# A change to a kernel

A Trainium2 kernel in Tile. Each change is traced through the code before it is run; then its result is given, and at the end why.

## The inputs

From the reference program:

~~~python
D_MODEL = 1024
BATCH = 1
SEQ = 256
DEPTH = 4
DEC_BATCH = 8
DEC_SEQ = 4
PAST_LEN = 2048
PAGE_SIZE = 128
N_MIXERS = 3
N_RET = (DEPTH + 2) // 3
N_SSD = (DEPTH + 1) // 3
N_GDN = DEPTH // 3
RET_HEADS = 4
RET_DK = D_MODEL // RET_HEADS
RET_DV = 2 * RET_DK
RET_QK = RET_HEADS * RET_DK
RET_V = RET_HEADS * RET_DV
RET_IN = 2 * RET_QK + 2 * RET_V
ROPE_BASE = 10000.0
SSD_INNER = 2 * D_MODEL
SSD_HEADDIM = 64
SSD_HEADS = SSD_INNER // SSD_HEADDIM
SSD_GROUPS = 8
SSD_STATE = 128
SSD_CONV_DIM = SSD_INNER + 2 * SSD_GROUPS * SSD_STATE
SSD_IN = SSD_INNER + SSD_CONV_DIM + SSD_HEADS
SSD_NORM_GROUP = SSD_INNER // SSD_GROUPS
GDN_KH = 8
GDN_VH = 16
GDN_DK = 128
GDN_DV = 128
GDN_KD = GDN_KH * GDN_DK
GDN_V = GDN_VH * GDN_DV
GDN_CONV_DIM = 2 * GDN_KD + GDN_V
GDN_IN = GDN_CONV_DIM + GDN_V + 2 * GDN_VH
CONV_W = 4
D_FF = 4 * D_MODEL
CHUNK = 64
RMS_EPS = 1e-6
kernel_name = "hybrid_retention_ssd_gdn_decoder_step"
~~~

The reference program's inputs, by name, type and shape:

~~~text
x_prompt: float32 [1, 256, 1024]
x_sample: float32 [8, 4, 1024]
state_ret: float32 [2, 8, 4, 256, 512]
state_ssd: float32 [1, 8, 32, 64, 128]
state_ssd_conv: float32 [1, 8, 3, 4096]
state_gdn: float32 [1, 8, 16, 128, 128]
state_gdn_conv: float32 [1, 8, 3, 4096]
norm_mix: float32 [4, 1024]
norm_mlp: float32 [4, 1024]
norm_final: float32 [1024]
ret_w_in: float32 [2, 1024, 6144]
ret_w_out: float32 [2, 2048, 1024]
ssd_w_in: float32 [1, 1024, 6176]
ssd_conv_w: float32 [1, 4, 4096]
ssd_conv_b: float32 [1, 4096]
ssd_dt_bias: float32 [1, 32]
ssd_a_log: float32 [1, 32]
ssd_d: float32 [1, 32]
ssd_norm: float32 [1, 2048]
ssd_w_out: float32 [1, 2048, 1024]
gdn_w_in: float32 [1, 1024, 6176]
gdn_conv_w: float32 [1, 4, 4096]
gdn_dt_bias: float32 [1, 16]
gdn_a_log: float32 [1, 16]
gdn_norm: float32 [1, 128]
gdn_w_out: float32 [1, 2048, 1024]
mlp_w_up: float32 [4, 1024, 4096]
mlp_w_down: float32 [4, 4096, 1024]
~~~

## The kernel

This version passes the check below. Parts that the changes do not touch are left out, as marked.

~~~python
import itertools
import numpy as np
from contextlib import ExitStack, nullcontext
import concourse.bass as bass
import concourse.tile as tile
from concourse import mybir
F32 = mybir.dt.float32
F32R = mybir.dt.float32r
I32 = mybir.dt.int32
AF = mybir.ActivationFunctionType
ALU = mybir.AluOpType
PSUM = bass.MemoryType.PSUM
D = 1024
SEQ = 256
DB, DS = 8, 4
NS = DB * DS
T = SEQ + NS
# ... lines 18 to 25 left out
RET_H, SSD_H, GDN_H = 4, 32, 16
# ... lines 27 to 29 left out
def make_consts():
# ... lines 31 to 42 left out
    dm = np.zeros((RET_H, 128, 416))
# ... lines 44 to 47 left out
        same = (ub[:, None] == ub[None, :]) & (ut[None, :] >= ut[:, None])
# ... lines 49 to 65 left out
    sel = np.zeros((128, 2))
# ... lines 67 to 85 left out
    s4 = sj & (jx[:, None] == jx[None, :])
# ... lines 87 to 93 left out
    lms = [s4 & (jt[:, None] // (2 * n) == jt[None, :] // (2 * n)) & ((jt // n % 2)[:, None] == 1) & ((jt // n % 2)[None, :] == 0)
           for n in (1, 2)]
    c["gdn_lms"] = np.stack(lms, axis=1).astype(f)
    same = jx[:, None] == ub[None, :]
    c["gdn_m4"] = np.stack([same & (jt[:, None] <= ut[None, :]), same & (ut[None, :] < jt[:, None])], axis=1).astype(f)
    u1 = np.zeros((128, 2, 128), f)
# ... lines 100 to 104 left out
def run(gen):
    for _ in gen:
        pass
class K:
    def __init__(self, ctx, tc, I, O, C, layers):
        self.tc, self.nc, self.I, self.O, self.C = tc, tc.nc, I, O, C
# ... lines 111 to 114 left out
        E = ctx.enter_context
        self.const = E(tc.tile_pool(name="const", bufs=1))
        self.xp = E(tc.tile_pool(name="xp", bufs=1))
        self.raw = E(tc.tile_pool(name="raw", bufs=2))
        self.wsp = E(tc.tile_pool(name="wsp", bufs=4))
# ... lines 120 to 123 left out
        def cload(name, shape=None, src=None):
            a = I[name] if src is None else src
            t = self.const.tile(list(a.shape) if shape is None else shape, F32, name="c_" + name)
            nc.sync.dma_start(t, a)
            return t
# ... lines 129 to 136 left out
        nc, I = self.nc, self.I
# ... lines 138 to 144 left out
        ps = self.ps("pv")
# ... lines 146 to 152 left out
    def ps(self, name, tag="m"):
        return self.psm.tile([128, 512], F32, name=name, tag=tag, bufs=2 if tag == "s" else 3)
# ... lines 155 to 158 left out
    def dense(self, xh, xl, w, evac, pre=None):
        nc, tc = self.nc, self.tc
        n, kt = w.shape[1], len(xh)
        cw = 2048 // kt
        sw = 1024 // kt
        for c0 in range(0, n, cw):
            cn = min(cw, n - c0)
            if pre is None:
                raw = self.raw.tile([128, kt, cn], F32, name="raw", tag="raw")
                with self.tc.high_priority(HP):
                    step = cn if self.started or c0 else sw
                    for s0 in range(0, cn, step):
                        nc.sync.dma_start(raw[:, :, s0:s0 + step],
                                          w[:, c0 + s0:c0 + s0 + step].rearrange("(k p) n -> p k n", p=128))
            else:
                raw = pre
            for s0 in range(0, cn, sw):
                sn = min(sw, cn - s0)
                hs, ls = [], []
                for kh in range(0, kt, kt // 2):
                    wh = self.wsp.tile([128, kt // 2, sn], F32R, name="wh", tag="wh")
                    wl = self.wsp.tile([128, kt // 2, sn], F32R, name="wl", tag="wl")
                    src = raw[:, kh:kh + kt // 2, s0:s0 + sn]
                    with self.tc.high_priority(HP):
                        nc.scalar.copy(wh, src)
                        first = self.hold.pop(0) if self.hold else None
                        with tc.issue_after(first.ins) if first else nullcontext():
                            nc.vector.tensor_tensor(out=wl, in0=src, in1=wh, op=ALU.subtract)
                    hs += [wh[:, k] for k in range(kt // 2)]
                    ls += [wl[:, k] for k in range(kt // 2)]
                for o in range(0, sn, 128):
                    os = slice(o, min(o + 128, sn))
                    self.ahead -= 1
                    if 0 <= self.ahead < 2:
                        ps = self.ps("psd", "s")[:, 0:T]
                    else:
                        ps = self.psd.tile([128, T], F32, name="psd", tag="d")
                    po = ps[:os.stop - o]
                    for k in range(kt):
                        nc.tensor.matmul(po, lhsT=hs[k][:, os], rhs=xh[k], start=(k == 0), stop=False)
                        nc.tensor.matmul(po, lhsT=hs[k][:, os], rhs=xl[k], start=False, stop=False)
                        self.last_mm = nc.tensor.matmul(po, lhsT=ls[k][:, os], rhs=xh[k], start=False,
                                                        stop=(k == kt - 1))
                    evac((c0 + s0 + o) // 128, ps)
                    yield kt * 3 * 0.124
# ... lines 204 to 223 left out
    def split(self, src, hi, lo):
        nc = self.nc
        nc.scalar.copy(hi, src)
        nc.vector.tensor_tensor(out=lo, in0=src, in1=hi, op=ALU.subtract)
    def rsqrt(self, ms, rows=slice(0, 128)):
        n = ms.shape[1]
        y = self.tmp.tile([128, 10], F32, name="rs_y", tag="rs_y", bufs=4)[:, 0:n]
        self.nc.gpsimd.tensor_tensor(out=y[rows], in0=ms[rows], in1=self.mhalf[rows].broadcast_to([rows.stop - rows.start, n]),
                                     op=ALU.pow)
        return y
    def norm_apply(self, rb):
        nc, nx = self.nc, self.nx
        for k in range(KT):
# ... lines 237 to 239 left out
            h = self.xp.tile([128, T], F32R, name=f"xh{k}", tag=f"xh{k}")
            l = self.xp.tile([128, T], F32R, name=f"xl{k}", tag=f"xl{k}")
            nc.scalar.activation(h, t, AF.Copy, scale=g)
# ... lines 243 to 247 left out
    def norm_add(self, k):
# ... lines 249 to 252 left out
        if k == KT - 1:
            sq = self.tf288("sq")
            nc.scalar.activation(sq, x, AF.Square)
            nc.vector.tensor_tensor(out=acc, in0=acc, in1=sq, op=ALU.add)
        if nx["g0"] < 64:
            h = self.xp.tile([128, T], F32R, name=f"xh{k}", tag=f"xh{k}")
            l = self.xp.tile([128, T], F32R, name=f"xl{k}", tag=f"xl{k}")
            nc.scalar.activation(h, x, AF.Copy, scale=g)
# ... lines 261 to 263 left out
        else:
            h = self.xp.tile([128, T], F32, name=f"xg{k}", tag=f"xh{k}")
            l = None
            if k < KT - 1:
                nc.scalar.activation(h, x, AF.Copy, scale=g)
            else:
                nc.vector.tensor_scalar(out=h, in0=x, scalar1=g, scalar2=None, op0=ALU.mult)
        nx["h"].append(h)
        nx["l"].append(l)
# ... lines 273 to 275 left out
        elif k < KT - 1:
            sq = self.tf288("sq")
            nc.scalar.activation(sq, x, AF.Square)
            nc.gpsimd.tensor_tensor(out=acc, in0=acc, in1=sq, op=ALU.add)
    def tok_rstd(self, acc, n, eps=EPS):
        nc = self.nc
        m = 3 * len(acc)
        ps = self.ps("ps_st", "s")
# ... lines 284 to 288 left out
        nc.vector.tensor_scalar(out=ms, in0=ps[:, 0:m], scalar1=1.0 / n, scalar2=eps, op0=ALU.mult, op1=ALU.add)
        return self.rsqrt(ms)
    def bcast(self, r, c):
        nc = self.nc
        ps = self.ps("ps_bc", "s")
        for g, (lo, hi) in enumerate(((0, 128), (128, 256), (256, 288))):
            rhs = self.ident if g < 2 else self.ident[:, 96:128]
            nc.tensor.matmul(ps[:, lo:hi], lhsT=r[:, 3 * c + g:3 * c + g + 1].broadcast_to([128, 128]), rhs=rhs,
                             start=True, stop=True)
        return ps
    def norm_finish(self):
        nc = self.nc
        r = self.tok_rstd([self.nx["acc"]], D)
        ps = self.bcast(r, 0)
        rb = self.xp.tile([128, T], F32, name="rb", tag="rb", bufs=2)
        nc.scalar.copy(rb, ps[:, 0:T])
        return rb
    def mixer(self, li):
        kind, j, i = self.layers[li]
        ctx = ExitStack()
        gen = (self.retention, self.ssd, self.gdn)[kind](ctx, j, i)
        next(gen)
        return ctx, gen
# ... lines 312 to 317 stand in the diff
            with tc.high_priority(1000):
                for h in range(2):
                    hs = slice(h * D // 2, (h + 1) * D // 2)
                    nc.sync.dma_start(xt[:, :, hs], I["x_prompt"][0].rearrange("(a p) d -> p a d", p=128)[:, :, hs])
                v = self.t128("norm_tok")[:32]
# ... lines 323 to 325 left out
                ps = self.ps("pv")
# ... lines 327 to 329 left out
            for k in range(KT):
                ps = self.ps("ps_x")
                ks = slice(k * 128, (k + 1) * 128)
# ... lines 333 to 339 left out
        next(cur[1])
        next(cur[1])
        for li in range(len(self.layers)):
            ctx, gen = cur
            run(gen)
# ... lines 345 to 350 left out
            with tc.tile_pool(name=f"mlp{i}", bufs=2) as mp:
                self.mlp(mp, i, 64 if last else self.layers[li + 1][2] * 8, None if last else cur[1])
        r = self.tok_rstd([self.nx["acc"]], D)
        with tc.tile_pool(name="fin", bufs=1) as fp:
# ... lines 355 to 357 left out
            for hlf in range(2):
                hs = slice(hlf * 512, (hlf + 1) * 512)
                for g, (lo, n) in enumerate(((0, 128), (128, 128), (256, 32))):
# ... lines 361 to 371 left out
                    else:
                        nc.scalar.activation(y[:n, g, hs], ps[:n, 0:512], AF.Copy, scale=sc[:n])
                nc.sync.dma_start(O["y_prompt"][0].rearrange("(a p) d -> p a d", p=128)[:, :, hs], y[:, 0:2, hs])
            for t in range(DS):
                nc.scalar.dma_start(O["y_sample"][:, t, :], y[t * DB:(t + 1) * DB, 2])
    def act_tiles(self):
        h = [self.actp.tile([128, T], F32R, name=f"ah{k}", tag=f"ah{k}") for k in range(KT)]
        l = [self.actp.tile([128, T], F32R, name=f"al{k}", tag=f"al{k}") for k in range(KT)]
        return h, l
    def add_out(self, k, ps):
        self.nc.vector.tensor_tensor(out=self.x[k], in0=self.x[k], in1=ps, op=ALU.add)
    def mlp(self, mp, i, nxt, consts):
        nc, I = self.nc, self.I
# ... lines 385 to 390 stand in the diff
                v = mp.tile([128, T], F32, name="v", tag="v")
                a = mp.tile([128, T], F32, name="a", tag="a")
                nc.scalar.activation(v, ps, AF.Relu)
# ... lines 394 to 400 stand in the diff
                nc.vector.tensor_tensor(out=rb2, in0=rb, in1=rb, op=ALU.mult)
            if q in (0, 2) and consts:
                next(consts)
            if q == 3:
                self.norm_start(nxt)
            def down(o, ps):
                t = self.t288("dn")
                nc.vector.tensor_tensor(out=t, in0=ps, in1=rb2, op=ALU.mult)
                e = nc.vector if q == 3 and o >= KT - 2 else nc.gpsimd
# ... lines 410 to 416 stand in the diff
    def w_out(self, w, m, act, i):
        if m == 3:
            self.norm_start(32 + i * 8)
        def ev(o, ps):
            self.add_out(o, ps)
            if m == 3:
                self.norm_add(o)
        yield from self.dense(act[0], act[1], w[m * 512:(m + 1) * 512, :], ev)
    def units(self, proj, chain, gate, fin, w, i, side=None):
# ... lines 426 to 436 left out
        run(proj(0))
# ... lines 438 to 445 left out
        run(out(3))
    def silu_gate(self, pool, ps, rb, tag):
# ... lines 448 to 455 left out
        nc.scalar.activation(th, gh, AF.Tanh, scale=0.5)
        nc.vector.scalar_tensor_tensor(out=sg, in0=th, scalar=1.0, in1=gh, op0=ALU.add, op1=ALU.mult)
        return sg
    def retention(self, ctx, j, i):
        nc, tc, I, O, C = self.nc, self.tc, self.I, self.O, self.C
        E = ctx.enter_context
# ... lines 462 to 471 left out
        nc.scalar.copy(rsum, istk)
        yield
        yield
        rp = E(tc.tile_pool(name=f"ret{i}", bufs=1))
        xh, xl = self.nx["h"], self.nx["l"]
        rb = cr = sr = None
        units = {}
        def proj(h):
# ... lines 480 to 482 left out
            for which, dst in ((0, q), (1, kk)):
                def ev(o, ps):
# ... lines 485 to 493 left out
                    else:
# ... lines 495 to 498 left out
                        nc.gpsimd.tensor_tensor(out=dst[:, 1], in0=dst[:, 1], in1=b, op=ALU.add)
                yield from self.dense(xh, xl, w[:, which * 1024 + h * 256:which * 1024 + (h + 1) * 256], ev)
# ... lines 501 to 511 left out
        def scan(h):
            u = units[h]
            q, kk, v = u["q"], u["k"], u["v"]
            dm = rp.tile([128, 416], F32, name="dm", tag="dm")
# ... lines 516 to 537 left out
            vst = rp.tile([128, 512], F32R, name="vst", tag="vst")
# ... lines 539 to 556 left out
            kst = rp.tile([128, 256], F32, name="kst", tag="kst")
# ... lines 558 to 581 left out
            ssq = rp.tile([128, 3], F32, name="ssq", tag="ssq", bufs=2)
# ... lines 583 to 603 left out
            for bp in range(4):
                S = rp.tile([128, 2, 2, 512], F32, name="S", tag="S", bufs=2)
# ... lines 606 to 612 left out
                for b in range(2):
# ... lines 614 to 616 left out
                    for z in range(2):
                        up = self.ps("ps_up")
# ... lines 619 to 655 left out
    def conv_setup(self, pool, w, buf):
# ... lines 657 to 659 left out
        with self.tc.tile_pool(name="bt", bufs=2) as bp:
# ... lines 661 to 750 left out
        V = nc.vector
        V.scalar_tensor_tensor(out=a, in0=x, scalar=-1.0, in1=x, op0=ALU.mult, op1=ALU.max)
        nc.scalar.activation(u, a, AF.Exp, scale=-1.0)
        V.tensor_scalar(out=a, in0=u, scalar1=2.0, scalar2=None, op0=ALU.add)
        V.reciprocal(a, a)
        V.tensor_tensor(out=s, in0=u, in1=a, op=ALU.mult)
        V.tensor_tensor(out=s2, in0=s, in1=s, op=ALU.mult)
        V.tensor_scalar(out=p, in0=s2, scalar1=1.0 / 17, scalar2=None, op0=ALU.mult)
        for k in (15, 13, 11, 9, 7, 5, 3):
            V.scalar_tensor_tensor(out=p, in0=p, scalar=1.0 / k, in1=s2, op0=ALU.add, op1=ALU.mult)
        V.scalar_tensor_tensor(out=p, in0=p, scalar=1.0, in1=s, op0=ALU.add, op1=ALU.mult)
        V.tensor_scalar(out=r, in0=x, scalar1=0.0, scalar2=None, op0=ALU.max)
        V.scalar_tensor_tensor(out=r, in0=p, scalar=2.0, in1=r, op0=ALU.mult, op1=ALU.add)
# ... lines 764 to 787 left out
    def ssd(self, ctx, j, i):
        nc, tc, I, O, C = self.nc, self.tc, self.I, self.O, self.C
        E = ctx.enter_context
        cp = E(tc.tile_pool(name=f"ssdc{i}", bufs=1))
        w = I["ssd_w_in"][j]
        V, A, G, PE = nc.vector, nc.scalar, nc.gpsimd, nc.tensor
        def cload(name):
            a = I[name]
            t = cp.tile(list(a.shape), F32, name="c_" + name)
            nc.sync.dma_start(t, a)
            return t
        tri, trs, tris, trss, istk, gmask = (cload(n) for n in
# ... lines 800 to 812 left out
        V.tensor_scalar(out=nea, in0=nea, scalar1=-1.0, scalar2=None, op0=ALU.mult)
        V.tensor_scalar(out=bias, in0=self.vec[:, 72:104], scalar1=0.5, scalar2=None, op0=ALU.mult)
        cw, cb = yield from self.conv_setup(cp, I["ssd_conv_w"][j], I["state_ssd_conv"][j])
        yield
        rp = E(tc.tile_pool(name=f"ssd{i}", bufs=1))
        xh, xl = self.nx["h"], self.nx["l"]
# ... lines 819 to 823 left out
        def bc3(ap, n):
            return ap.unsqueeze(2).broadcast_to([ap.shape[0], ap.shape[1], n])
        def bcm(ap, n):
            return ap.unsqueeze(1).broadcast_to([ap.shape[0], n, ap.shape[1]])
        tok = self.gates_tok(rp, xh, xl, w[:, 6144:6176], wg, rb)
        V.tensor_tensor(out=tok, in0=tok, in1=bcm(dtb, 3), op=ALU.add)
# ... lines 830 to 837 left out
        V.tensor_tensor(out=lab, in0=bc3(la2[0:32, 2, 0:32], DB), in1=bcm(self.maskb[0:32], 32), op=ALU.mult)
        ps = self.ps("ps_ct")
        def mm(o, l, r, start=True, stop=True):
            PE.matmul(o, lhsT=l, rhs=r, start=start, stop=stop)
# ... lines 842 to 863 left out
        ps = self.ps("ps_cT")
# ... lines 865 to 870 left out
        V.scalar_tensor_tensor(out=cts, in0=cth, scalar=self.sel[:64, 0:1], in1=ps[:64, 0:T], op0=ALU.mult, op1=ALU.add)
# ... lines 872 to 881 left out
        def scan(m):
# ... lines 883 to 940 left out
            for g in range(2):
# ... lines 942 to 945 left out
                S = [rp.tile([128, DB, 128], F32, name="S", tag="S", bufs=3) for q in range(2)]
# ... lines 947 to 960 left out
                for q in range(2):
                    for bh in range(2):
                        up = self.ps("ps_up")
                        mm(up, xwt[:, (2 * g + q) * 128:(2 * g + q + 1) * 128],
                           bm[:, 4 * bh:4 * bh + 4].rearrange("p b n -> p (b n)"))
                        if bh == 0:
                            for b in range(4):
                                A.activation(S[q][:, 4 * bh + b], S[q][:, 4 * bh + b], AF.Copy,
                                             scale=dec[:, 4 * m + 2 * g + q, 4 * bh + b:4 * bh + b + 1])
                            s4 = S[q][:, 4 * bh:4 * bh + 4].rearrange("p b n -> p (b n)")
# ... lines 971 to 980 left out
            for g in range(2):
                gs = slice(64 * g, 64 * g + 64)
                V.tensor_tensor(out=yis[gs].rearrange("p (h d) -> p h d", d=64),
                                in0=yi[gs, 0:256].rearrange("p (h d) -> p h d", d=64),
                                in1=bc3(ect[gs, 8 * m + 4 * g:8 * m + 4 * g + 4], 64), op=ALU.mult)
            yv = []
            for pr in range(4):
                g = pr // 2
                y = self.ps("ps_y")
                Ps = []
                for r in range(2):
                    hl = 2 * pr + r
                    h = 8 * m + hl
                    bc = self.ps("ps_cbc", "s")
                    mm(bc[:, 0:T], e2[:, h:h + 1].broadcast_to([64, 128]), cts)
                    Et = rp.tile([128, 416], F32, name="Et", tag="Et", bufs=3)
                    for (o, n, src, gi) in ((160, 128, 0, 0), (0, 128, 128, 1), (128, 32, 256, 2)):
                        A.activation(Et[:, o:o + n], bc[:, src:src + n], AF.Relu, scale=-1.0, bias=ct[:, gi, h:h + 1])
                    A.activation(Et[:, 288:416], bc[:, 128:256], AF.Exp, bias=rc0[:, h:h + 1])
                    A.activation(Et[:, 0:288], Et[:, 0:288], AF.Exp, scale=-1.0)
# ... lines 1001 to 1003 left out
                    cs = slice(64 * hl, 64 * hl + 64)
# ... lines 1005 to 1007 left out
                    Ps.append(P)
                mm(y[:, 256:288], yis[64 * g:64 * g + 64, (pr % 2) * 128:(pr % 2 + 1) * 128], istk[64 * g:64 * g + 64],
                   True, False)
                for r in range(2):
                    hl = 2 * pr + r
                    mm(y[64 * r:64 * r + 64, 256:288], xds[0:32, 64 * hl:64 * hl + 64], Ps[r][0:32, 128:160], False, True)
                t = rp.tile([128, T], F32, name="yv", tag=f"yv{pr}")
                V.scalar_tensor_tensor(out=t, in0=xs[pr], scalar=dsk[:, 4 * m + pr:4 * m + pr + 1], in1=y[:, 0:T],
                                       op0=ALU.mult, op1=ALU.add)
                yv.append(t)
            ps = self.ps("ps_ps")
            for pr in range(4):
                for tt in range(2):
                    mm(ps[:, pr * 128:(pr + 1) * 128], xw[:, tt, pr * 128:(pr + 1) * 128], btok[:, tt, pr // 2],
                       tt == 0, tt == 1)
            pst = rp.tile([128, 4, 128], F32, name="pst", tag="k2", bufs=2)
            A.copy(pst.rearrange("p a b -> p (a b)"), ps)
            nc.sync.dma_start(O["p_ssd"][j, 0, hs].rearrange("(q r) p n -> (r p) q n", r=2), pst)
            u["y"] = yv
            yield YS[5]
        def gate(m):
            sgs = []
            def ev(o, ps):
                sgs.append(self.silu_gate(rp, ps, st["rb"], f"sg{o}"))
            yield from self.dense(xh, xl, w[:, m * 512:(m + 1) * 512], ev)
            units[m]["sg"] = sgs
        def fin(m, ah, al):
            u = units.pop(m)
            acc = []
            for a in range(4):
                y = u["y"][a]
                G.tensor_tensor(out=y, in0=y, in1=u["sg"][a], op=ALU.mult)
                if a % 2 == 0:
                    acc.append(rp.tile([128, T], F32, name="gacc", tag=f"gacc{a}"))
                    A.activation(acc[-1], y, AF.Square)
                else:
                    sq = self.tf288("gsq")
                    A.activation(sq, y, AF.Square)
                    V.tensor_tensor(out=acc[-1], in0=acc[-1], in1=sq, op=ALU.add)
# ... lines 1047 to 1049 left out
            for g in range(2):
                ps = self.bcast(r, g)
                for q in range(2):
# ... lines 1053 to 1057 left out
                    self.split(o, ah[a], al[a])
        self.units(proj, scan, gate, fin, I["ssd_w_out"][j], i)
    def gdn(self, ctx, j, i):
        nc, tc, I, O, C = self.nc, self.tc, self.I, self.O, self.C
        E = ctx.enter_context
        cp = E(tc.tile_pool(name=f"gdnc{i}", bufs=1))
        w = I["gdn_w_in"][j]
        V, A, G, PE = nc.vector, nc.scalar, nc.gpsimd, nc.tensor
        ident = self.ident
        def cload(name):
            a = I[name]
# ... lines 1069 to 1076 stand in the diff
        e2 = cp.tile([64, 16], F32R, name="e2")
        dtb = self.rowbc(cp, "dtb", I["gdn_dt_bias"][j], 16)
        nea = self.rowbc(cp, "nea", I["gdn_a_log"][j], 16)
        wg = self.gates_load(cp, w[:, 6144:6176])
        yield
        A.copy(e2, istk)
        A.activation(nea, nea, AF.Exp)
        V.tensor_scalar(out=nea, in0=nea, scalar1=-1.0, scalar2=None, op0=ALU.mult)
        cw, cb = yield from self.conv_setup(cp, I["gdn_conv_w"][j], I["state_gdn_conv"][j])
        yield
        rp = E(tc.tile_pool(name=f"gdn{i}", bufs=1))
        xh, xl = self.nx["h"], self.nx["l"]
        gk = rp.tile([128, DB, 128], F32, name="gk", tag="vm", bufs=2).rearrange("p a b -> p (a b)")
# ... lines 1090 to 1097 left out
        def bc3(ap, n):
            return ap.unsqueeze(2).broadcast_to([ap.shape[0], ap.shape[1], n])
        def bcm(ap, n):
            return ap.unsqueeze(1).broadcast_to([ap.shape[0], n, ap.shape[1]])
        def mm(o, l, r, start=True, stop=True):
            PE.matmul(o, lhsT=l, rhs=r, start=start, stop=stop)
        def small(name, *sh):
            return rp.tile([128] + list(sh), F32, name=name)
        tok = self.gates_tok(rp, xh, xl, w[:, 6144:6176], wg, rb)
        beta, g = small("beta", 3, 16), small("g", 3, 16)
        ax = self.t128("ax")[:, 0:48].rearrange("p (g h) -> p g h", g=3)
        A.activation(beta, tok[:, :, 0:16], AF.Tanh, scale=0.5)
        V.tensor_scalar(out=beta, in0=beta, scalar1=0.5, scalar2=0.5, op0=ALU.mult, op1=ALU.add)
        V.tensor_tensor(out=ax, in0=tok[:, :, 16:32], in1=bcm(dtb, 3), op=ALU.add)
        sp = self.softplus(rp, ax.rearrange("p g h -> p (g h)"), 48)
        V.tensor_tensor(out=g, in0=sp.rearrange("p (g h) -> p g h", g=3), in1=bcm(nea, 3), op=ALU.mult)
        gd = small("gd", 2, 2, 32)
# ... lines 1115 to 1117 left out
        g2, b2 = small("g2", 4), small("b2", 4)
        for q in range(4):
            qs = slice(32 * q, 32 * q + 32)
# ... lines 1121 to 1123 left out
        V.tensor_tensor(out=gb, in0=bcm(g[0:32, 2], DB), in1=bc3(self.maskb[0:32], 16), op=ALU.mult)
        ps = self.ps("ps_gc")
        for tt in range(2):
            mm(ps[:, 16 * tt:16 * tt + 16], tri, g[:, tt])
            mm(ps[:, 36 + 16 * tt:52 + 16 * tt], trs, g[:, tt])
        mm(ps[:, 32:36], t4i, g2)
# ... lines 1130 to 1141 stand in the diff
        V.scalar_tensor_tensor(out=nbe, in0=beta[:, 1], scalar=-1.0, in1=eg1, op0=ALU.mult, op1=ALU.mult)
        V.scalar_tensor_tensor(out=nbe2, in0=b2, scalar=-1.0, in1=eg2, op0=ALU.mult, op1=ALU.mult)
        ps = self.ps("ps_cT")
        for tt in range(2):
            mm(ps[:64, 128 * tt:128 * tt + 128], gd[:, tt].rearrange("p d h -> p (d h)"), tri)
        cth = rp.tile([64, 256], F32R, name="cth")
        cts = rp.tile([64, 256], F32R, name="cts")
        A.copy(cth, ps[:64, 0:256])
        V.scalar_tensor_tensor(out=cts, in0=cth, scalar=self.sel[:64, 0:1], in1=ps[:64, 0:256], op0=ALU.mult, op1=ALU.add)
        units = {}
        Ye = rp.tile([128, 8, 128], F32, name="Ye")
        G.memset(Ye, 0.0)
        T64 = rp.tile([64, 8, 64], F32, name="T64")
        G.memset(T64, 0.0)
        def proj(m):
# ... lines 1157 to 1159 left out
            for (c0, dst) in ((m * 256, [qk[:, 0], qk[:, 1]]), (1024 + m * 256, [qk[:, 2], qk[:, 3]]), (2048 + m * 512, v)):
                yield from self.conv_dense(rp, xh, xl, w[:, c0:c0 + len(dst) * 128], c0 // 128, rb, cw, cb, None, dst, tails, tl)
            units[m] = {"qk": qk, "v": v, "tails": tails}
        def kt(name, tag, bufs, shape=(128, 4, 128)):
# ... lines 1164 to 1166 left out
        def prep(m):
# ... lines 1168 to 1170 left out
            for kh in range(2):
                ps = self.ps("ps_dif", "s")
                h0 = 4 * m + 2 * kh
                for r in range(2):
                    mm(ps[:, r * 256:(r + 1) * 256], e2[:, h0 + r:h0 + r + 1].broadcast_to([64, 128]), cts)
                Et = rp.tile([128, 2, 2, 128], F32, name="Et", tag=f"Et{kh}")
                pv = ps.rearrange("p (r t y) -> p r t y", r=2, t=2)
                for r in range(2):
                    for tt in range(2):
                        A.activation(Et[:, r, tt], pv[:, r, tt], AF.Abs, bias=nct[:, tt, h0 + r:h0 + r + 1])
                er = rp.tile([128, 2, 128], F32, name="er", tag="er")
                A.activation(er, pv[:, :, 1], AF.Exp)
                e_ = Et.rearrange("p r t y -> p (r t y)")
                A.activation(e_, e_, AF.Exp, scale=-1.0)
                G.tensor_tensor(out=qd[:, 2 * kh:2 * kh + 2], in0=er, in1=bcm(qk[:, kh, 128:256], 2), op=ALU.mult)
                Es.append(Et)
# ... lines 1187 to 1189 left out
            mm(ps[:, 0:32], b32, rb2)
            e1 = rp.tile([128, 32], F32, name="e1", tag="e1")
            V.tensor_scalar(out=e1, in0=ps[:, 0:32], scalar1=gc[:, 32 + m:33 + m], scalar2=None, op0=ALU.subtract)
            A.activation(e1, e1, AF.Abs)
            A.activation(e1, e1, AF.Exp, scale=-1.0)
            self.conv_state(rp, u["tails"], O["p_gdn_conv"][j], O["s_gdn_conv"][j], "on", 2)
            ssq = rp.tile([128, 10], F32, name="ssq", tag="ssq", bufs=2)
            kt_ = kt("ktok", "vn", 1)
            for z in range(2):
                ps = self.ps("ps_qk")
                for tt in range(2):
                    for a in range(2):
                        o = (2 * tt + a) * 128
                        PE.transpose(ps[:, o:o + 128], qk[:, 2 * z + a, tt * 128:(tt + 1) * 128], ident)
                sq = rp.tile([128, 4, 128], F32, name="sq", tag="sq")
                A.activation(flat(sq), ps, AF.Square)
                if z:
                    A.copy(flat(kt_), ps)
                V.reduce_sum(ssq[:, 4 * z:4 * z + 4], sq, axis=mybir.AxisListType.X)
            ps = self.ps("ps_qs")
            for a in range(2):
                for q in range(4):
                    mm(ps[32 * q:32 * q + 32, a * 128:(a + 1) * 128], qk[:, 2 * a + q // 2, SEQ:T], ident)
# ... lines 1213 to 1219 stand in the diff
            eq = rp.tile([128, 5], F32, name="eq", tag="eq", bufs=2)
            rk2 = rp.tile([128, 5], F32, name="rk2", tag="rk2")
            rk = self.rsqrt(ssq)
            G.tensor_scalar(out=eq[:, 0:4], in0=ssq[:, 0:4], scalar1=128.0 * EPS, scalar2=None, op0=ALU.mult)
            G.tensor_scalar(out=eq[:, 4:5], in0=ssq[:, 8:9], scalar1=128.0 * EPS, scalar2=None, op0=ALU.mult)
            gm = kt("gm", "gm", 1, (128, 2, 2, 256))
            for tt in range(2):
                ps = self.ps("ps_gram")
                ts = slice(tt * 128, tt * 128 + 128)
                for kh in range(2):
                    mm(ps[:, kh * 256:kh * 256 + 256], qk[:, 2 + kh, ts], qk[:, kh:4:2, ts])
                V.tensor_tensor(out=gm[:, tt], in0=ps.rearrange("p (h y) -> p h y", h=2), in1=bcm(gmask, 2), op=ALU.mult)
            ps2 = self.ps("ps_gram2")
            for q in range(4):
                cs = slice(32 * q, 32 * q + 32)
# ... lines 1235 to 1241 left out
            hs = slice(4 * m, 4 * m + 4)
            def two(ap):
                return ap.unsqueeze(len(ap.shape)).broadcast_to(list(ap.shape) + [2])
# ... lines 1245 to 1260 left out
            for b in range(4):
                bs = slice(32 * b, 32 * b + 32)
                A.copy(Lc[bs], L[bs, :, bs])
            for kh in range(2):
                for r in range(2):
                    G.tensor_tensor(out=Es[kh][:, r], in0=Es[kh][:, r], in1=gm[:, :, kh, 0:128], op=ALU.mult)
            Ls = rp.tile([128, 32, 32], F32, name="Ls", tag="vm", bufs=2)
            V.transpose(Ls, Lc.rearrange("p t y -> p y t").unsqueeze(2).broadcast_to([128, 32, 4, 8]))
            X = rp.tile([128, 32, 8], F32, name="X", tag="X")
            V.tensor_copy(X, xi0)
            for i_ in range(31):
                n, kk = 31 - i_, i_ // 4 + 1
                t = Lc.rearrange("p t y -> p (t y)")[:, 0:n * kk].rearrange("p (n k) -> p n k", k=kk)
                V.tensor_tensor(out=t, in0=bc3(Ls[:, i_, i_ + 1:32], kk), in1=bcm(X[:, i_, 0:kk], n), op=ALU.mult)
# ... lines 1275 to 1277 left out
            for b in range(4):
                bs = slice(32 * b, 32 * b + 32)
                V.transpose(Ye[bs, :, bs], Tm[bs])
            for b in range(2):
                bs = slice(32 * b, 32 * b + 32)
                G.tensor_copy(T64[bs, :, bs], Tm[bs])
            sm = rp.tile([128, 2, 32], F32, name="sm", tag="sm")
            V.tensor_tensor(out=sm[:, 0], in0=ps2[:, 0:32], in1=i4, op=ALU.mult)
            V.scalar_tensor_tensor(out=sm[:, 1], in0=ps2[:, 32:64], scalar=sc2[:, 0:1], in1=s4, op0=ALU.mult, op1=ALU.mult)
            V.tensor_tensor(out=sm, in0=sm, in1=bcm(e1, 2), op=ALU.mult)
            yield YG[2]
            kd, vbs = kt("kd", "gm", 1, (128, 2, 4, 128)), []
            for tt in range(2):
                G.tensor_tensor(out=kd[:, tt].rearrange("p (k r) y -> p k r y", r=2),
                                in0=kt_[:, 2 * tt:2 * tt + 2].unsqueeze(2).broadcast_to([128, 2, 2, 128]),
                                in1=ek[:, tt, hs].rearrange("p (k r) -> p k r", r=2).unsqueeze(3).broadcast_to([128, 2, 2, 128]),
                                op=ALU.mult)
                ps = self.ps("ps_v")
                for h in range(4):
                    PE.transpose(ps[:, h * 128:(h + 1) * 128], v[h][:, tt * 128:(tt + 1) * 128], ident)
                vb = kt("vb", "vb", 2)
                for h in range(4):
                    A.activation(vb[:, h], ps[:, h * 128:(h + 1) * 128], AF.Copy, scale=be1[:, tt, h:h + 1])
                vbs.append(vb)
# ... lines 1302 to 1305 left out
            A.activation(vb2, ps[:, 0:128], AF.Copy, scale=sc2[:, 1:2])
# ... lines 1307 to 1310 left out
            def expand(k, t):
                G.tensor_tensor(out=t.rearrange("p (c y) -> p c y", c=4), in0=bcm(sm[:, 1], 4),
                                in1=lms[:, k].rearrange("p (c y) -> p c y", c=4), op=ALU.mult)
            expand(0, t)
            V.tensor_tensor(out=Tm2, in0=ident, in1=t, op=ALU.subtract)
            PE.transpose(ps[:, 0:128], Tm2, ident)
            yield YG[4]
            Y2 = rp.tile([128, 128], F32, name="Y2", tag="Y2")
            A.copy(Y2, ps[:, 0:128])
# ... lines 1320 to 1323 left out
            A.copy(W2, ps[:, 128:256])
# ... lines 1325 to 1328 left out
            G.tensor_tensor(out=at2.rearrange("p (c y) -> p c y", c=4), in0=bcm(sm[:, 0], 4),
                            in1=b32.rearrange("p (c y) -> p c y", c=4), op=ALU.mult)
            u.update(Tm=Tm, L=L, at=Es, qd=qd, kd=kd, vb=vbs, ncf=ncf, eq=eq, sc2=sc2, Y2=Y2, x4=x4, vb2=vb2, at2=at2)
        def sample(m):
            u = units[m]
            while "x4" not in u:
                yield None
            qk, Y2, x4, vb2, at2, sc2, eq = (u[n] for n in ("qk", "Y2", "x4", "vb2", "at2", "sc2", "eq"))
            on2 = u["on2"] = rp.tile([128, 128], F32, name="on2", tag="on2")
            for pr in range(2):
# ... lines 1339 to 1349 stand in the diff
                kS = rp.tile([128, 2, 64], F32, name="kS", tag="kS", bufs=2)
                for a in range(2):
                    A.copy(kS[:, a].rearrange("p (h t b) -> p h b t", h=2, b=DB), pv[:, :, :, 4 * a:4 * a + 4])
                pu = self.ps("ps_u2", "s")
                for a in range(2):
                    mm(pu[hp, a * 128:(a + 1) * 128], kS[:, a], ident)
                qo, r2, o2 = (rp.tile([128, 128], F32, name=n_, tag=n_) for n_ in ("qo", "r2", "o2"))
                V.scalar_tensor_tensor(out=r2[hp], in0=pu[hp, 128:256], scalar=sc2[hp, 2:3], in1=vb2[hp], op0=ALU.mult,
                                       op1=ALU.add)
                A.activation(qo[hp], pu[hp, 0:128], AF.Copy, scale=eg2[hp, m:m + 1])
                yield 1.0
                pn = self.ps("ps_n2", "s")
# ... lines 1362 to 1398 stand in the diff
                V.scalar_tensor_tensor(out=ms[hp], in0=oo[hp], scalar=1.0 / 128, in1=eq[hp, 4:5], op0=ALU.mult, op1=ALU.add)
                r = self.rsqrt(ms, hp)
                A.activation(on2[hp], o2[hp], AF.Copy, scale=r[hp])
        def loop(m):
            u = units[m]
            hs = slice(4 * m, 4 * m + 4)
# ... lines 1405 to 1411 left out
            for c in range(2):
                lo = slice(64 * c, 64 * c + 32)
# ... lines 1414 to 1416 left out
            for t in range(8):
                for c in range(2):
                    lo = slice(64 * c, 64 * c + 32)
                    mm(ps[lo, 32 * t:32 * t + 32], Tm[lo, t], W[lo, t])
            for c in range(2):
                lo = slice(64 * c, 64 * c + 32)
                A.copy(Ye[lo, :, 64 * c + 32:64 * c + 64], ps[lo, 0:256].rearrange("p (t y) -> p t y", t=8))
# ... lines 1424 to 1434 left out
            A.copy(Ye[0:64, :, 64:128], ps[0:64].rearrange("p (t y) -> p t y", t=8))
            yield YG[9]
            on = []
            def solve(tt, r):
# ... lines 1439 to 1442 left out
                A.copy(flat(vn), ps)
# ... lines 1444 to 1449 left out
            def output(tt, vn, S):
                po = self.ps("ps_o")
                for h in range(4):
                    h_ = slice(h * 128, (h + 1) * 128)
# ... lines 1454 to 1461 left out
                V.scalar_tensor_tensor(out=ms.rearrange("p (k r) -> p k r", r=2), in0=oo.rearrange("p (k r) -> p k r", r=2),
                                       scalar=1.0 / 128, in1=bc3(eq[:, 2 * tt:2 * tt + 2], 2), op0=ALU.mult, op1=ALU.add)
                r = self.rsqrt(ms)
                t = kt("on", "on", 2)
                for h in range(4):
                    A.activation(t[:, h], po[:, h * 128:(h + 1) * 128], AF.Copy, scale=r[:, h:h + 1])
                on.append(t)
# ... lines 1469 to 1472 left out
            A.copy(flat(S1), ps)
            Sd = kt("Sd", "Sd", 1)
            G.tensor_tensor(out=Sd, in0=S1, in1=bc3(cd[:, hs], 128), op=ALU.mult)
# ... lines 1476 to 1481 left out
            for h in range(4):
                V.scalar_tensor_tensor(out=r1[:, h], in0=ps[:, h * 128:(h + 1) * 128], scalar=ncf[:, h:h + 1], in1=r1[:, h],
                                       op0=ALU.mult, op1=ALU.add)
# ... lines 1485 to 1488 left out
            V.tensor_tensor(out=flat(Sd), in0=flat(Sd), in1=ps, op=ALU.add)
            nc.sync.dma_start(O["p_gdn"][j, 0, hs].rearrange("h k v -> k h v"), Sd)
# ... lines 1491 to 1493 left out
        def gate(m):
            sgs = []
            def ev(o, ps):
                sgs.append(self.silu_gate(rp, ps, st["rb"], f"sg{o}"))
            yield from self.dense(xh, xl, w[:, 4096 + m * 512:4096 + (m + 1) * 512], ev)
            units[m]["sg"] = sgs
        def fin(m, ah, al):
            u = units.pop(m)
            on = u["on"] + [u["on2"]]
            for h in range(4):
                hp = slice(32 * h, 32 * h + 32)
                ps = self.ps("ps_oT")
                PE.transpose(ps[:, 0:128], on[0][:, h], ident)
                PE.transpose(ps[:, 128:256], on[1][:, h], ident)
                PE.transpose(ps[:, 256:288], on[2][hp], ident[hp, hp])
                o = self.tf288("o")
                V.scalar_tensor_tensor(out=o, in0=ps[:, 0:T], scalar=self.vec[:, 120:121], in1=u["sg"][h],
                                       op0=ALU.mult, op1=ALU.mult)
                self.split(o, ah[h], al[h])
            yield 0.0
        def scan(m):
# ... lines 1515 to 1520 stand in the diff
    ("p_gdn", (1, 1, 16, 128, 128)), ("p_gdn_conv", (1, 1, 3, CONV_D)),
    ("s_ret", (2, DB, 4, 256, 512)), ("s_ssd", (1, DB, 32, 64, 128)), ("s_ssd_conv", (1, DB, 3, CONV_D)),
    ("s_gdn", (1, DB, 16, 128, 128)), ("s_gdn_conv", (1, DB, 3, CONV_D)),
]
def trunk(tc, I, O, C, layers):
    with ExitStack() as ctx:
        K(ctx, tc, I, O, C, layers).run()
def kernel(**inputs):
    import concourse.bacc as bacc
    from concourse.bass_utils import run_bass_kernel_spmd
    C = make_consts()
# ... lines 1532 to 1534 left out
    I = {n: nc.dram_tensor(n, a.shape, mybir.dt.from_np(a.dtype), kind="ExternalInput").ap()
         for n, a in arrays.items()}
    O = {n: nc.dram_tensor(n, s, F32, kind="ExternalOutput").ap() for n, s in OUTS}
    layers = [(kind, j, i) for i, (kind, j) in enumerate(LAYERS)]
    with tile.TileContext(nc) as tc:
        trunk(tc, I, O, C, layers)
    r = run_bass_kernel_spmd(nc, [arrays], core_ids=[0])
    return tuple(r.results[0][n] for n, _ in OUTS)
~~~

## The check

Each version is built for the chip and then run in the instruction-level simulator with its race detector on. The run must end, and the outputs must be finite and agree with the reference within bounds. A version can fail by a data race, a semaphore race, a deadlock, NaN or inf, wrong values, a read of memory that it has not written, or a refusal by the build. The simulator fills memory that was never written with NaN and refuses most reads of bytes that still belong to an earlier tile. Tile gives a tile its slot at its first write; tiles of one tag take their slots in the order in which the code first writes them, while other ready work may be reordered; a deadlock over slots is found when the kernel is built.

## Change 1, to the kernel above

~~~diff
--- before.py
+++ after.py
@@ -312,6 +312,11 @@
     def run(self):
         nc, tc, I, O = self.nc, self.tc, self.I, self.O
         self.x = [self.xp.tile([128, T], F32, name=f"x{k}", tag=f"x{k}") for k in range(KT)]
+        self.late = {"x4": self.xp.tile([128, 4, 2, 128], F32, name="x4", tag="x4"),
+                     "cd": self.xp.tile([128, 128], F32, name="cd", tag="cd")}
+        for t in self.late.values():
+            nc.gpsimd.memset(t, 0.0)
+        self.later = None
         with tc.tile_pool(name="inp", bufs=1) as ip:
             xt = ip.tile([128, 2, D], F32, name="xt")
             xs = ip.tile([NS, D], F32, name="xs")
@@ -385,6 +390,11 @@
         xh, xl = self.nx["h"], self.nx["l"]
         acc0 = self.nx
         rb2 = None
+        late = self.later(mp) if self.later else iter(())
+        self.later = None
+        def blocks(gen):
+            for _ in gen:
+                next(late, None)
         for q in range(4):
             ah, al = self.act_tiles()
             def up(o, ps):
@@ -394,7 +404,7 @@
                 nc.gpsimd.tensor_tensor(out=a, in0=v, in1=v, op=ALU.mult)
                 nc.scalar.activation(ah[o], v, AF.Square)
                 nc.vector.tensor_tensor(out=al[o], in0=a, in1=ah[o], op=ALU.subtract)
-            run(self.dense(xh, xl, I["mlp_w_up"][i, :, q * 1024:(q + 1) * 1024], up))
+            blocks(self.dense(xh, xl, I["mlp_w_up"][i, :, q * 1024:(q + 1) * 1024], up))
             if q == 0:
                 rb = self.norm_finish()
                 rb2 = mp.tile([128, T], F32, name="rb2", bufs=1)
@@ -410,7 +420,8 @@
                 e.tensor_tensor(out=self.x[o], in0=self.x[o], in1=t, op=ALU.add)
                 if q == 3:
                     self.norm_add(o)
-            run(self.dense(ah, al, I["mlp_w_down"][i, q * 1024:(q + 1) * 1024, :], down))
+            blocks(self.dense(ah, al, I["mlp_w_down"][i, q * 1024:(q + 1) * 1024, :], down))
+        run(late)
     def act_quarter(self, m):
         return [[self.actp.tile([128, T], F32R, name=f"a{p}{k}", tag=f"a{p}{4 * (m % 2) + k}") for k in range(4)]
                 for p in "hl"]
@@ -1069,8 +1080,7 @@
             t = cp.tile(list(a.shape), F32, name="c_" + name)
             nc.sync.dma_start(t, a)
             return t
-        b32, lms, gmask, m4, xi0, u1 = (cload(n) for n in (
-            "gdn_b32", "gdn_lms", "gdn_gm", "gdn_m4", "gdn_x0", "gdn_u1"))
+        b32, lms, gmask, m4, xi0 = (cload(n) for n in ("gdn_b32", "gdn_lms", "gdn_gm", "gdn_m4", "gdn_x0"))
         i4, s4 = m4[:, 0], m4[:, 1]
         istk = cp.tile([64, 16], F32, name="istk")
         nc.sync.dma_start(istk, I["ssd_istk"][0:64, 0:16])
@@ -1130,12 +1140,13 @@
         mm(ps[:, 68:72], t4s, g2)
         mm(ps[:, 72:88], self.ones, g[:, 1])
         mm(ps[:, 88:216], self.ones[0:32], gb.rearrange("p b h -> p (b h)"))
-        gc, ge = small("gc", 36), small("ge", 216)
+        gc, ge = small("gc", 36), small("ge", 88)
         A.copy(gc, ps[:, 0:36])
-        A.activation(ge, ps[:, 0:216], AF.Exp)
+        A.activation(ge, ps[:, 0:88], AF.Exp)
+        late = self.late
+        A.activation(late["cd"], ps[:, 88:216], AF.Exp)
         eg1, eg2, ek, ek2 = ge[:, 16:32], ge[:, 32:36], ge[:, 36:68].rearrange("p (t h) -> p t h", t=2), ge[:, 68:72]
         cd = ge[:, 72:88]
-        cd2 = ge[:, 88:216].rearrange("p (b h) -> p b h", b=DB)
         nct = small("nct", 2, 16)
         V.tensor_scalar(out=nct.rearrange("p t h -> p (t h)"), in0=gc[:, 0:32], scalar1=-1.0, scalar2=None, op0=ALU.mult)
         nbe, nbe2 = small("nbe", 16), small("nbe2", 4)
@@ -1213,7 +1224,7 @@
             sq = rp.tile([128, 4, 128], F32, name="sq", tag="sq")
             A.activation(flat(sq)[:, 0:256], ps[:, 0:256], AF.Square)
             V.reduce_sum(ssq[:, 8:10], sq[:, 0:2], axis=mybir.AxisListType.X)
-            x4 = rp.tile([128, 2, 128], F32, name="x4", tag="x4")
+            x4 = late["x4"][:, m]
             A.activation(x4[:, 0], ps[:, 128:256], AF.Copy, scale=ek2[:, m:m + 1])
             yield YG[0]
             V.tensor_scalar(out=ssq, in0=ssq, scalar1=EPS, scalar2=None, op0=ALU.add)
@@ -1339,11 +1350,9 @@
                 hp = slice(64 * pr, 64 * pr + 64)
                 pT = self.ps("ps_kS", "s")
                 pv = pT[:, 0:128].rearrange("p (h b c) -> p h b c", h=2, b=DB)
-                Sts = []
                 for h in range(2):
                     St = rp.tile([128, DB, 128], F32, name="St", tag="St", bufs=3)
                     nc.sync.dma_start(St, I["state_gdn"][j, :, 4 * m + 2 * pr + h].rearrange("b k v -> k b v"))
-                    Sts.append(St)
                     for b in range(DB):
                         mm(pv[:, h, b], St[:, b], qk[:, pr:4:2, SEQ + b:T:DB])
                     yield 1.8
@@ -1362,37 +1371,10 @@
                 mm(pn[hp, 0:128], Y2[hp, hp], r2[hp])
                 A.copy(x4[hp, 1], pn[hp, 0:128])
                 yield 1.0
-                ps = self.ps("ps_x4", "s")
-                for h in range(2):
-                    mm(ps[:, 256 * h:256 * h + 256], u1[hp, h], x4[hp].rearrange("p a k -> p (a k)"))
-                pv = ps.rearrange("p (h a k) -> p h a k", h=2, a=2)
-                xh4 = rp.tile([128, 2, 2, 128], F32R, name="xh4", tag="xh4")
-                kst = rp.tile([128, 2, 128], F32R, name="kst", tag="kst")
-                vst = rp.tile([128, 2, 128], F32, name="vst", tag="vst")
-                A.copy(xh4.rearrange("p h a k -> p (h a k)"), ps)
-                V.scalar_tensor_tensor(out=vst, in0=xh4[:, :, 1], scalar=self.sel[:, 0:1], in1=pv[:, :, 1],
-                                       op0=ALU.mult, op1=ALU.add)
-                V.scalar_tensor_tensor(out=kst, in0=xh4[:, :, 0], scalar=self.sel[:, 1:2], in1=pv[:, :, 0],
-                                       op0=ALU.mult, op1=ALU.add)
                 po = self.ps("ps_o2", "s")
                 mm(po[hp, 0:128], at2[hp, hp], x4[hp, 1])
                 V.tensor_tensor(out=o2[hp], in0=qo[hp], in1=po[hp, 0:128], op=ALU.add)
                 yield 1.0
-                for h in range(2):
-                    hl = 2 * pr + h
-                    vm = rp.tile([128, DB, 128], F32R, name="vm", tag="vm", bufs=2)
-                    G.tensor_tensor(out=vm, in0=bcm(vst[:, h], DB), in1=bc3(self.maskb, 128), op=ALU.mult)
-                    St = Sts[h]
-                    for bh in range(2):
-                        up = self.ps("ps_up", "s")
-                        mm(up, kst[:, h], vm[:, 4 * bh:4 * bh + 4].rearrange("p b n -> p (b n)"))
-                        for b in range(4):
-                            bb = 4 * bh + b
-                            A.activation(St[:, bb], St[:, bb], AF.Copy, scale=cd2[:, bb, 4 * m + hl:4 * m + hl + 1])
-                        s4_ = St[:, 4 * bh:4 * bh + 4].rearrange("p b n -> p (b n)")
-                        V.tensor_tensor(out=s4_, in0=s4_, in1=up, op=ALU.add)
-                    nc.sync.dma_start(O["s_gdn"][j, :, 4 * m + hl].rearrange("b k v -> k b v"), St)
-                    yield 0.5
                 oo = rp.tile([128, 1], F32, name="oo1", tag="oo1", bufs=2)
                 A.activation(qo[hp], o2[hp], AF.Square, accum_out=oo[hp])
                 ms = rp.tile([128, 1], F32, name="ms1", tag="ms1", bufs=2)
@@ -1515,6 +1497,56 @@
             yield from prep(m)
             yield from loop(m)
         self.units(proj, scan, gate, fin, I["gdn_w_out"][j], i, sample)
+        self.later = lambda pool: self.gdn_states(pool, j)
+    def gdn_states(self, pool, j):
+        nc, I, O = self.nc, self.I, self.O
+        V, A, G, PE = nc.vector, nc.scalar, nc.gpsimd, nc.tensor
+        x4, cd = self.late["x4"], self.late["cd"].rearrange("p (b h) -> p b h", b=DB)
+        u1 = pool.tile([128, 2, 128], F32, name="u1", bufs=1)
+        nc.sync.dma_start(u1, I["gdn_u1"])
+        Sts = []
+        def load(hd):
+            St = pool.tile([128, DB, 128], F32, name="St", tag="St", bufs=4)
+            nc.sync.dma_start(St, I["state_gdn"][j, :, hd].rearrange("b k v -> k b v"))
+            Sts.append(St)
+        load(0)
+        load(1)
+        yield
+        for hd in range(GDN_H):
+            m, pr, h = hd // 4, hd % 4 // 2, hd % 2
+            if hd + 2 < GDN_H:
+                load(hd + 2)
+            if h == 0:
+                hp = slice(64 * pr, 64 * pr + 64)
+                ps = self.ps("ps_x4", "s")
+                for q in range(2):
+                    PE.matmul(ps[:, 256 * q:256 * q + 256], lhsT=u1[hp, q], rhs=x4[hp, m].rearrange("p a k -> p (a k)"),
+                              start=True, stop=True)
+                pv = ps.rearrange("p (h a k) -> p h a k", h=2, a=2)
+                xh4 = pool.tile([128, 2, 2, 128], F32R, name="xh4", tag="xh4")
+                kst = pool.tile([128, 2, 128], F32R, name="kst", tag="kst")
+                vst = pool.tile([128, 2, 128], F32, name="vst", tag="vst")
+                A.copy(xh4.rearrange("p h a k -> p (h a k)"), ps)
+                V.scalar_tensor_tensor(out=vst, in0=xh4[:, :, 1], scalar=self.sel[:, 0:1], in1=pv[:, :, 1],
+                                       op0=ALU.mult, op1=ALU.add)
+                V.scalar_tensor_tensor(out=kst, in0=xh4[:, :, 0], scalar=self.sel[:, 1:2], in1=pv[:, :, 0],
+                                       op0=ALU.mult, op1=ALU.add)
+                yield
+            vm = pool.tile([128, DB, 128], F32R, name="vm", tag="vm")
+            G.tensor_tensor(out=vm, in0=vst[:, h].unsqueeze(1).broadcast_to([128, DB, 128]),
+                            in1=self.maskb.unsqueeze(2).broadcast_to([128, DB, 128]), op=ALU.mult)
+            St = Sts[hd]
+            for b in range(DB):
+                A.activation(St[:, b], St[:, b], AF.Copy, scale=cd[:, b, hd:hd + 1])
+            yield
+            for bh in range(2):
+                up = self.ps("ps_up", "s")
+                PE.matmul(up, lhsT=kst[:, h], rhs=vm[:, 4 * bh:4 * bh + 4].rearrange("p b n -> p (b n)"), start=True,
+                          stop=True)
+                s4 = St[:, 4 * bh:4 * bh + 4].rearrange("p b n -> p (b n)")
+                V.tensor_tensor(out=s4, in0=s4, in1=up, op=ALU.add)
+            nc.sync.dma_start(O["s_gdn"][j, :, hd].rearrange("b k v -> k b v"), St)
+            yield
 OUTS = [
     ("y_prompt", (1, SEQ, D)), ("y_sample", (DB, DS, D)),
     ("p_ret", (2, 1, 4, 256, 512)), ("p_ssd", (1, 1, 32, 64, 128)), ("p_ssd_conv", (1, 1, 3, CONV_D)),
~~~

### Trace

1. The diff in order:
- `run`: `self.late` holds `x4` [128,4,2,128] F32 (pool `xp`, tag `x4`) and `cd` [128,128] F32 (pool `xp`, tag `cd`). Both get a Pool memset. `self.later = None`.
- `mlp`: a generator `late`, a helper `blocks` that steps it once per dense block, and a final `run(late)`.
- `gdn` constants: `u1` leaves pool `cp`.
- `gdn` gates: `ge` goes from 216 to 88 columns; columns 88:216 of the PSUM tile now go by Exp into `late["cd"]`; `cd2` goes.
- `prep`: `x4` becomes the slice `late["x4"][:, m]`.
- `sample`: `Sts` and the state update are removed (tags `xh4`, `kst`, `vst`, and the `vm`, `ps_x4`, `ps_up` uses there).
- new `gdn_states`: pool tags `u1`, `St` (4 bufs), `xh4`, `kst`, `vst`, `vm` (2 each), PSUM tag `s`, DMA to `s_gdn`.

2. Tags in `xp`. The pool is `tc.tile_pool(name="xp", bufs=1)`. The line just above the new one is `self.x = [self.xp.tile([128, T], F32, name=f"x{k}", tag=f"x{k}") for k in range(KT)]`. Does any of these tags equal `x4` or `cd`? `KT` is defined in a left-out line, so it has to be derived. The MLP up projection has 1024 output columns per quarter, and `up` writes `ah[o]` for o = 0..7, where `ah` has `range(KT)` entries; the down projection then uses kt = len(ah) with `w[q*1024:(q+1)*1024]` rearranged as `(k p) n` with p=128, so kt = 8. KT is 8. The list therefore makes tags x0, x1, x2, x3, x4, x5, x6, x7. At k=4 the tag is `x4`, the same as the new tile's. `cd` matches none of the printed `xp` tags (x, xh, xl, rb).

3. What does sharing mean here? Tiles with one tag in one pool share `bufs` slots, sized to the largest. With bufs=1 there is one slot, of max(4·2·128·4, 288·4) = max(4096, 1152) = 4096 bytes per partition. It can hold either `self.x[4]` or `late["x4"]`, not both at once.

4. Who takes the slot first? The `tile()` calls do not take it; the first write does. The first write of `late["x4"]` is `nc.gpsimd.memset(t, 0.0)`, traced before the `inp` pool opens. The residual tiles are filled after that, in the `for k in range(KT): ps = self.ps("ps_x")` loop or its left-out lines, since the input DMAs into `xt` come later than the memset. So the slot goes to `late["x4"]`, and `self.x[4]`'s first write waits for its release.

5. When is `late["x4"]` released? A release depends on all accessors of the tile. They are the memset; in `prep(m)`, `A.activation(x4[:, 0], ps[:, 128:256], AF.Copy, scale=ek2[:, m:m + 1])`; in `sample(m)`, `A.copy(x4[hp, 1], pn[hp, 0:128])` and the read `mm(po[hp, 0:128], at2[hp, hp], x4[hp, 1])`; and in `gdn_states`, the matmuls with `rhs=x4[hp, m]`. The last is at hd = 14 (m=3, pr=1), during the MLP behind the GDN layer.

6. Can those accessors run before `self.x[4]` is written? The `prep` input is `mm(ps[32 * q:32 * q + 32, a * 128:(a + 1) * 128], qk[:, 2 * a + q // 2, SEQ:T], ident)`, and `qk` comes from `conv_dense(rp, xh, xl, ...)`. `xh` and `xl` are all eight tiles, h[4] among them, which `norm_add` makes from the residual; `dense` sums over k = 0..7. The residual for k=4 is `self.x[4]`, updated through `add_out` (`in0=self.x[k]`) and the MLP's `e.tensor_tensor(out=self.x[o], in0=self.x[o], in1=t, ...)`. So the accessors depend on x[4] values, and x[4]'s first write depends on their release. That is a cycle.

7. Would the opposite order escape it? Were `self.x[4]` given the slot first, the memset would wait for the last use of x[4]. Its uses include the adds of the GDN layer's MLP and the one after it. `late["x4"]` is then written late, yet the GDN output (`po` from `x4[hp, 1]`) feeds `on2`, then `fin`, then the w_out adds into every residual tile. This order is a cycle as well. One slot cannot serve two tiles whose lives overlap from the start to the last layers.

8. Remaining places. `late["cd"]`: Exp writes 128 columns from `ps[:, 88:216]`, viewed as b=8, h=16; `cd[:, b, hd:hd+1]` for hd up to 15 is in range and matches the old `cd2`. `ge` of 88 covers 72:88 for `cd`. Both operands are legal on ScalarE.

9. Generator count: 1 yield after the first loads, then per head 2 and per pair 1 more: 1 + 32 + 8 = 41. The dense calls give 4·(8+8) = 64 blocks, so `late` ends within them and `run(late)` finds nothing. The closure is set once, after `units` of `gdn`, and cleared in the next `mlp`. This closes.

10. `St` slots: hd=0 enters with loads 0 and 1 made, then 2 is loaded; hd=2 loads 4, which takes the slot of 0, whose store was issued at the end of hd=0. At hd=13 load 15 takes slot 3 after head 11. No wait on a later write arises. `kst` and `vst` are renewed per pair with 2 bufs and read only within the pair.

11. Matmul shapes: `u1[hp, q]` is [64,128] and `x4[hp, m]` flattens to [64,256]; both start at partition 0 or 64. Two outputs of 256 fp32 fill exactly one 2 KiB bank, and both use start=True; the Trainium skill (PSUM) says such a start clears bits, not data, and each half is a finished group, so the first half survives. `up` is 512 fp32, one bank.

12. Space: the `mlp` pool gains 1024 + 16384 + 4096 + 2048 + 2048 + 8192 = 33792 bytes in the GDN layer, while the GDN pools, larger users, belong to another context whose closing lines are left out. The total cannot be formed.

13. Weighing: the shapes, counts and rotations close. The tag `x4` in the one-buffer pool `xp` is certain on every schedule and blocks the first write of `self.x[4]`, before any layer runs. Slots are assigned when the kernel is built, so the forecast is a deadlock over slots found by the build's scheduler.

Verdict before the run: it deadlocks (chance of passing: 3 in 100).

### Result

The version deadlocked.

~~~text
DeadlockException: Deadlock detected!
Tile x4_90 (needed by I-165, InstTensorCopy from kernel.py::341) is waiting for a slot of tag 'x4' (without tag= or offset=, a tile's tag is its name) of pool 'xp' (bufs=1); all of that tag's slots are held by x4_94.
Tile ssq_2261 (needed by I-2262, InstMemset from kernel.py::594) is waiting for a slot of tag 'ssq' (without tag= or offset=, a tile's tag is its name) of pool 'ret0' (bufs=2); all of that tag's slots are held by ssq_1390, ssq_668.
Tile wh_378 (needed by I-380, InstTensorCopy from kernel.py::183) is waiting for a slot of tag 'wh' (without tag= or offset=, a tile's tag is its name) of pool 'wsp' (bufs=4); all of that tag's slots are held by wh_250, wh_301, wh_343, wh_374.
Tile raw_485 (needed by I-486, InstDMACopy from kernel.py::171) is waiting for a slot of tag 'raw' (without tag= or offset=, a tile's tag is its name) of pool 'raw' (bufs=2); all of that tag's slots are held by raw_336, raw_414.
Tile S_834 (needed by I-835, InstDMACopy from kernel.py::618) is waiting for a slot of tag 'S' (without tag= or offset=, a tile's tag is its name) of pool 'ret0' (bufs=2); all of that tag's slots are held by S_744, S_769.
Tile dm_1277 (needed by I-1278, InstDMACopy from kernel.py::527) is waiting for a slot of tag 'dm' (without tag= or offset=, a tile's tag is its name) of pool 'ret0' (bufs=1); all of that tag's slots are held by dm_555.
If the tiles on a line above must be live at the same time, raise bufs= for their tag or give some of them another tag.
  line 1571, in kernel: with tile.TileContext(nc) as tc:
~~~

## Trying a fix

Steps 2 to 6 found this fault. `x4_94`, likely `late["x4"]` after its memset, holds the only slot of tag `x4` in `xp` (bufs=1). `x4_90`, needed by I-165, is likely `self.x[4]`. A repair is a separate tag, since both must live.

~~~diff
--- before.py
+++ after.py
@@ -313,5 +313,5 @@
         nc, tc, I, O = self.nc, self.tc, self.I, self.O
         self.x = [self.xp.tile([128, T], F32, name=f"x{k}", tag=f"x{k}") for k in range(KT)]
-        self.late = {"x4": self.xp.tile([128, 4, 2, 128], F32, name="x4", tag="x4"),
+        self.late = {"x4": self.xp.tile([128, 4, 2, 128], F32, name="late_x4", tag="late_x4"),
                      "cd": self.xp.tile([128, 128], F32, name="cd", tag="cd")}
         for t in self.late.values():
~~~

With its own tag, `late["x4"]` no longer competes with `self.x[4]`, so the residual tile can be written at once. The slot of `x4` shrinks from 4096 to 1152 bytes and the new one takes 4096, so `xp` grows by 1152 bytes per partition. The total cannot be formed from printed lines, and the 33792 bytes added to the `mlp` pool carry the main risk. The deferred updates hold no PSUM tile across a yield, and `St` rotates without a cycle. Chance of passing: 82 in 100.

The patched version passed the check.

The run confirms that a separate tag cures the fault: with `late_x4` the build ends and every check passes, though the patched version was not run on a chip. The deferred updates stay as the change set them out, and no order is added. The price is 1152 more bytes per partition in `xp`, as the forecast counted. That `x4_90` at I-165 is `self.x[4]` was marked likely, since its writer stands in left-out lines; the numbers 90 and 94 fit the order of the `tile()` calls, in which the fifth residual tile comes four before `late["x4"]`.

## Why change 1 failed

Tiles of one tag in one pool share its `bufs` slots, and a slot is free again only after the last accessor of the tile that holds it. Before the change the GDN tile with tag `x4` was allocated from `rp`, while the residual tiles came from `xp`. Equal tags in two pools share nothing, and moving the tile into `xp` removed that separation.

On a chip. The build stops while the instructions are being ordered, so no program exists and nothing reaches a chip.

The trace in hindsight. The forecast was right. Steps 2 to 4 decided it, and step 6 gives the dependence that makes the wait endless. The message bears out the shared tag and which tile holds the slot; the value of KT it does not show, and that rests on step 2's derivation. Recounts hold for the 41 yields against 64 blocks and for the 33792 bytes. The reverse order in step 7 was not run. Step 12 left the space total open, and step 2 could compare `cd` only with printed tags. The patched version settles that the space suffices, and the checks of steps 8 to 11 as far as the simulator goes. It keeps the tag `cd` in `xp` and passes, so that tag brings no deadlock.

To carry over. When a change adds a long-lived tile to an existing pool, compare its tag with every tag of that pool, with formatted ones such as `f"x{k}"` expanded. A match makes the tiles share the slots of that tag, which is a fault where more of them must live at once than there are slots.
